# A change to a kernel

A Trainium2 kernel in raw Bass. Each change is traced through the code before it is run; then its result is given, and at the end why.

## The inputs

From the reference program:

~~~python
D_MODEL = 1024
BATCH = 1
SEQ = 512
DEPTH = 2
GRID_W = 64
CTX_LEN = 256
HEAD_DIM = 64
A_HEADS = D_MODEL // 128
A_KV_HEADS = A_HEADS // 4
A_GROUP = A_HEADS // A_KV_HEADS
B_HEADS = D_MODEL // 256
B_VDIM = 2 * HEAD_DIM
A_WIDTH = A_HEADS * HEAD_DIM
B_WIDTH = B_HEADS * B_VDIM
D_MIX = A_WIDTH + B_WIDTH
A_Q = A_HEADS * HEAD_DIM
A_KV = A_KV_HEADS * HEAD_DIM
B_QK = B_HEADS * 2 * HEAD_DIM
B_V = B_HEADS * B_VDIM
COL_SIZES = (A_Q, A_KV, A_KV, B_QK, B_QK, B_V)
D_IN = sum(COL_SIZES)
D_FF = ((8 * D_MODEL // 3 + 127) // 128) * 128
CONV_W = 3
Q_BLOCK = 128
ROPE_THETA = 10000.0
EPS = 1e-6
kernel_name = "hybrid_gqa_diffattn_convffn_dit"
_drawn_inputs = setup_inputs
def setup_inputs(seed: int = 0) -> dict:
    key = jax.random.key(seed)
    ks = jax.random.split(key, 24)
    f32 = jnp.float32
    nrm = lambda k, shape, s: jax.random.normal(k, shape, f32) * s
    return {
        "x": nrm(ks[0], (BATCH, SEQ, D_MODEL), 1.0),
        "c": nrm(ks[1], (BATCH, D_MODEL), 1.0),
        "ctx": nrm(ks[2], (BATCH, CTX_LEN, D_MODEL), 1.0),
        "c_ctx": nrm(ks[3], (D_MODEL,), 1.0),
        "w_ada": nrm(ks[4], (DEPTH, D_MODEL, 6 * D_MODEL), 0.3 * D_MODEL ** -0.5),
        "b_ada": nrm(ks[5], (DEPTH, 6 * D_MODEL), 0.02),
        "g_attn": 1.0 + nrm(ks[6], (DEPTH, D_MODEL), 0.02),
        "w_in": nrm(ks[7], (DEPTH, D_MODEL, D_IN), D_MODEL ** -0.5),
        "g_qa": 1.0 + nrm(ks[8], (DEPTH, HEAD_DIM), 0.02),
        "g_ka": 1.0 + nrm(ks[9], (DEPTH, HEAD_DIM), 0.02),
        "lam_q1": nrm(ks[10], (DEPTH, HEAD_DIM), 0.1),
        "lam_k1": nrm(ks[11], (DEPTH, HEAD_DIM), 0.1),
        "lam_q2": nrm(ks[12], (DEPTH, HEAD_DIM), 0.1),
        "lam_k2": nrm(ks[13], (DEPTH, HEAD_DIM), 0.1),
        "g_sub": 1.0 + nrm(ks[14], (DEPTH, B_VDIM), 0.02),
        "w_o": nrm(ks[15], (DEPTH, D_MIX, D_MODEL), D_MIX ** -0.5),
        "g_ffn": 1.0 + nrm(ks[16], (DEPTH, D_MODEL), 0.02),
        "w_up": nrm(ks[17], (DEPTH, D_MODEL, 2 * D_FF), D_MODEL ** -0.5),
        "conv_w": nrm(ks[18], (DEPTH, CONV_W, 2 * D_FF), CONV_W ** -0.5),
        "conv_b": nrm(ks[19], (DEPTH, 2 * D_FF), 0.02),
        "w_down": nrm(ks[20], (DEPTH, D_FF, D_MODEL), D_FF ** -0.5),
        "g_final": 1.0 + nrm(ks[21], (D_MODEL,), 0.02),
    }
def setup_inputs(seed=0):
    import zlib
    import numpy as np
    out = dict(_drawn_inputs(seed))
    spreads = {}
    factors = {'g_attn': 8.0,
     'g_qa': 8.0,
     'g_ka': 8.0,
     'lam_q1': 8.0,
     'lam_k1': 8.0,
     'lam_q2': 4.483,
     'lam_k2': 3.747,
     'g_sub': 8.0,
     'g_ffn': 8.0,
     'conv_b': 8.0,
     'g_final': 2.742}
    for name, (base, spread) in spreads.items():
        noise = np.random.default_rng([zlib.crc32(name.encode()), seed]).standard_normal(out[name].shape)
        drawn = base * np.exp(spread * noise) if base else spread * noise
        out[name] = __import__('jax').numpy.asarray(drawn.astype(out[name].dtype))
    for name, factor in factors.items():
        out[name] = (out[name] * factor).astype(out[name].dtype)
    return out
~~~

## The kernel

This version passes the check below. Parts that the changes do not touch are left out, as marked.

~~~python
import math
from contextlib import ExitStack
import concourse.bass as bass
from concourse import mybir
D = 1024
DEPTH = 2
SEQ, CTX = 512, 256
TOK = SEQ + CTX
GRID_W = 64
P = 128
HD = 64
KT = D // P
# ... lines 13 to 23 left out
LAYER_UNITS = IN_TILES + KT + 2 * FF_TILES + len(PARTS) * KT
N_UNITS = DEPTH * LAYER_UNITS
RAW, RING = 2, 4
# ... lines 27 to 40 left out
TAIL = 4
# ... lines 42 to 45 left out
FIRST_OUT = [4, 2]
# ... lines 47 to 63 left out
def unit0(l):
    return l * LAYER_UNITS
def in_unit(l, u):
    return unit0(l) + u
def wo_unit(l):
    return unit0(l) + IN_TILES
def half_unit(l, d, second):
    return wo_unit(l) + (RING + d // 2 if second else (d - FIRST_OUT[l]) // 2 % RING)
def part_tiles(l):
    return range(FIRST_OUT[l], KT)
def up_unit(l, part):
    return wo_unit(l) + KT + sum(2 * n + KT for n in PARTS[:part])
def down_unit(l, part):
    return up_unit(l, part) + 2 * PARTS[part]
# ... lines 78 to 97 left out
def mixing_plan(l, counts):
# ... lines 99 to 113 left out
    for n, it in enumerate(items):
# ... lines 115 to 123 left out
    units = [dict(u=u, c=in_unit(l, u), what=unit_kind(u), groups=unit_groups(l, u), banks=unit_banks(u))
             for u in range(IN_TILES)]
# ... lines 126 to 181 left out
        before = rope_free.get(u < 12)
# ... lines 183 to 197 left out
    def weights(c):
        u = c - RING - unit0(l)
# ... lines 200 to 208 left out
    for u in range(B_TILE):
        y = units[u]
        project(y)
        weights(unit0(l) + u + RING)
# ... lines 213 to 266 left out
    def b_unit(u):
        y = units[u]
        project(y)
        weights(unit0(l) + u + RING)
# ... lines 271 to 278 left out
    def home(y):
# ... lines 280 to 282 left out
        elif b == 1:
# ... lines 284 to 406 left out
    for it in items:
# ... lines 408 to 433 left out
    for d in part_tiles(l):
        u = half_unit(l, d, False) - wo_unit(l)
# ... lines 436 to 440 left out
        if d % 2:
            c = wo_unit(l) + RING + u
            wh = op("ACT", "WH", 1.06, 700 + d, [x["last"]], c=c, P=x["last"])
            wl = op("POOL", "WL", 2.45, 700 + d, [wh], c=c, WH=wh)
            if l == 0:
                op("SP", "LU", .1, 0, [wl], c=c + RAW)
# ... lines 447 to 454 left out
    for d in range(1, FIRST_OUT[l], 2):
        unit_job[half_unit(l, d, False) - wo_unit(l)] = n_part[0] + d + 1
# ... lines 457 to 497 left out
def backbone(nc, x_in, cc_in, small_in, lam_in, tab_in, sel_in, first_in, ada_in, w_in, out, x_spill, c_spill):
# ... lines 499 to 572 left out
    part_o = place("part_o", [P, KT - min(FIRST_OUT), TOK], f32, R_H)
# ... lines 574 to 578 left out
    w_raw = place("w_raw", [P, RAW, UNIT], f32, R_W)
# ... lines 580 to 622 left out
    with ctx:
# ... lines 624 to 644 left out
        w_lo_done = sem("w_lo_done")
# ... lines 646 to 735 left out
        def wait_unit(e, c, i=0):
# ... lines 737 to 739 left out
            elif r < IN_TILES + RING:
                e.wait_ge(part_done, parts_before(l) + plans[l]["unit_job"][r - IN_TILES])
            elif r < IN_TILES + KT:
                wait_tile(e, wo_unit(l) + 2 * (r - IN_TILES - RING) + 1)
# ... lines 744 to 747 left out
        def parts_before(l):
            return sum(p["parts"] + FIRST_OUT[p["l"]] for p in plans[:l])
# ... lines 750 to 776 left out
        def squares_base(j):
            return 0 if j == 0 else KT + (KT + TAIL) * (j - 1)
# ... lines 779 to 786 left out
        def tile_out(l, c, g):
            t0, t1 = token_groups(l)[g]
            if l == DEPTH - 1 and c - up_unit(l, 0) < RING - 1:
# ... lines 790 to 807 left out
        def _(sp):
            def load_unit(c, i=0, first=False):
                if not first:
                    sp.wait_ge(w_lo_done, 4 * i + (c - RAW + 1))
                sp.dma_start(w_raw[:, c % RAW, :], w_in[4 * i + c, :, :]).then_inc(w_loaded[c % RAW], 16)
# ... lines 813 to 819 left out
            def units(a, b):
                for c, n, turns in unit_runs(a, b):
                    if turns > 1:
                        with sp.Fori(0, turns) as i:
                            for j in range(n):
                                load_unit(c + j, i)
                    else:
                        for j in range(n):
                            load_unit(c + j)
# ... lines 829 to 832 left out
            for g in range(n_first):
                if g == n_first - 2:
                    for n in range(RAW):
# ... lines 836 to 840 left out
            for n in range(RAW, RING):
# ... lines 842 to 858 left out
            units(2 * RING, wo_unit(0) + RING + RAW)
# ... lines 860 to 874 left out
            next_unit = wo_unit(0) + RING + RAW + (KT - FIRST_OUT[0]) // 2
            n = MID_EARLY
            for ahead in (MID_EARLY + MID_LATE[0] + MID_SLOTS, MID_EARLY + sum(MID_LATE[:2]) + MID_SLOTS, MID_END - MID_ADA):
                while n < min(ahead, MID_END - MID_ADA):
                    load_mid(n)
                    n += 1
                load_unit(next_unit)
                next_unit += 1
            sp.wait_ge(pv_done, plans[0]["items"][-1]["V"][-1]["no"])
            sp.dma_start(c_bc[:, :, :], c_spill).then_inc(c_loaded, 16)
            for c in range(next_unit, up_unit(0, 0) + RING):
                load_unit(c)
            a = 5 * KT
            for part, n in enumerate(PARTS):
                u = up_unit(0, part) + RING
                with sp.Fori(0, n // 2) as i:
                    for j in (0, 2):
                        for unit in (u + j, u + j + 1):
                            load_unit(unit, i)
                        per_pair = ADA_PER_PAIR[part]
                        for tile in range(a + j // 2 * per_pair, a + (j // 2 + 1) * per_pair):
                            load_ada(tile, i, turn=2 * per_pair)
                a += n * ADA_PER_PAIR[part]
                u = down_unit(0, part) + RING
                for j in range(KT):
                    load_unit(u + j)
                    if j < ADA_IN_DOWN[part]:
                        load_ada(a)
                        a += 1
            assert a == DEPTH * N_ADA
            u = unit0(1) + RING
            units(u, u + RAW)
            load_sel(1)
            units(u + RAW, N_UNITS)
        @block.gpsimd
        def _(pool):
            def split_unit(c, i=0):
                pool.wait_ge(w_hi_done, 4 * i + (c + 1))
                nc.gpsimd.tensor_tensor(w_lo[:, c % RING, :], w_raw[:, c % RAW, :],
                                        w_hi[:, c % RING, :].bitcast(f32), ALU.subtract).then_inc(w_lo_done, 1)
            def units(a, b):
                for c, n, turns in unit_runs(a, b):
                    if turns > 1:
                        with pool.Fori(0, turns) as i:
                            for j in range(n):
                                split_unit(c + j, i)
                    else:
                        for j in range(n):
                            split_unit(c + j)
            def mixing(plan):
                for x in plan["order"]["POOL"]:
                    if x["kind"] == "WL":
                        split_unit(x["c"])
                    elif x["kind"] == "R1":
                        y = x["y"]
                        home = y["u"] >= 12
                        pool.wait_ge(proj_copied, y["EV"][0]["no"])
                        if x["before"]:
                            pool.wait_ge(roped_done, x["before"]["no"])
                        elif y["temps"]:
                            for done in scores_done:
                                pool.wait_ge(done, y["temps"]["no"])
                        nc.gpsimd.tensor_tensor(straight[home][:, :], raw_of(y)[:, 0:SEQ], tabs[:, 0, :], ALU.mult) \
                            .then_inc(straight_done, 1)
                    elif x["kind"] == "R2":
                        y = x["y"]
                        home = y["u"] >= 12
                        pool.wait_ge(swapped_done, y["SH"]["no"])
                        nc.gpsimd.tensor_tensor(swapped[home][:, :], swapped[home][:, :], tabs[:, 1, :], ALU.mult) \
                            .then_inc(swapped_scaled, 1)
                    else:
                        it = x["it"]
                        k = it["k1"] - it["k0"]
                        pool.wait_ge(recip_done, x["RC"]["no"])
                        buf = p_sb[:, it["slots"][x["lane"]], 0:k]
                        r = x["r"]
                        nc.gpsimd.tensor_tensor(buf, buf, ri[:, r:r + 1].broadcast_to([P, k]),
                                                ALU.mult).then_inc(scaled_done, 1)
            pool.wait_ge(w_lo_done, RAW)
            for n in range(RAW, RING):
# ... lines 955 to 964 stand in the diff
                for k, (bank, col) in enumerate(pieces):
                    r = n_r[:, cols + k:cols + k + 1].broadcast_to([P, P])
                    pe.wait_ge(scales_done, stat_index(s) + 1)
                    nc.tensor.matmul(ps[:, bank, col:col + P], r, ident, start=True, stop=True).then_inc(spread_done, 1)
            def first_norm_stats():
                pe.wait_ge(sqsum_done, KT)
                for t in range(n_tiles(norms[0])):
                    mm = nc.tensor.matmul(ps[:, 5, t:t + 1], sqsum[:, t * P:(t + 1) * P], ones[:, 0:1],
                                          start=True, stop=True)
                mm.then_inc(ss_done, 1)
            def first_norm_spread():
                spread_stats(("norm", 0, 0), 0, [(6 + t // 4, (t % 4) * P) for t in range(n_tiles(norms[0]))])
            def part_stats(j, i):
                _, t0, t1 = parts_of(j)[i]
                bank = stats_at(j, i)
                pe.wait_ge(sqsum_done, squares_base(j) + KT + i * TAIL)
                for n, t in enumerate(range(t0, t1, P)):
                    mm = nc.tensor.matmul(ps[:, bank, n:n + 1], sqsum[:, t:t + P], ones[:, 0:1],
                                          start=True, stop=True)
                mm.then_inc(ss_done, 1)
            def part_spread(j, i):
                _, t0, t1 = parts_of(j)[i]
                spread_stats(("norm", j, i), t0 // P, [(spread_at(j, i), n * P) for n in range((t1 - t0) // P)])
            def tail_units(c, kn, moving, j):
                l = (j - 1) // 2
                for i, (g, t0, t1) in enumerate(parts_of(j)):
                    for n in range(TAIL):
                        if i == 0:
                            pe.wait_ge(w_lo_done, (c + n if moving else half_unit(l, KT - TAIL + n, True)) + 1)
                            pe.wait_ge(bank_read, evac_index(c + n) - 3)
                        for k in range(kn):
                            if moving:
                                w = ((c + n) % RING, slice(k * P, (k + 1) * P))
                                lhs = (w_hi[:, w[0], w[1]], w_lo[:, w[0], w[1]])
                                rhs = (moving[0][:, k, t0:t1], moving[1][:, k, t0:t1])
                            else:
                                lhs, rhs = half_weights(l, KT - TAIL + n, k, True), half_output(k, True, t0, t1)
                            mm = three(ps[:, bank_of(c + n) + i, 0:t1 - t0], lhs, rhs, k == 0, k == kn - 1)
                        mm.then_inc(unit_done if i else tail_done, 1)
                        if i == 1 and n == 0:
                            part_stats(j, 0)
                        if i == 1 and n == 1:
                            part_spread(j, 0)
            def three(out, lhs, rhs, first, last):
                (lh, ll), (rh, rl_) = lhs, rhs
                nc.tensor.matmul(out, lh, rh, start=first, stop=False)
                nc.tensor.matmul(out, lh, rl_, start=False, stop=False)
                return nc.tensor.matmul(out, ll, rh, start=False, stop=last)
            def first_tiles(l):
                units = plans[l]["units"][:FIRST_TILES]
                for y in units:
                    pe.wait_ge(w_lo_done, y["c"] + 1)
                if l > 0:
                    for i, (g, t0, t1) in enumerate(parts_of(2 * l)):
                        if i == 1:
                            pe.wait_ge(bank_read, evac_index(units[0]["c"] - 1) + 1)
                        for k in range(KT):
                            pe.wait_ge(h_lo_done, h_no(2 * l, k, i) + 1)
                            for y in units:
                                w = (y["c"] % RING, slice(k * P, (k + 1) * P))
                                mm = three(ps[:, y["banks"][g], 0:t1 - t0], (w_hi[:, w[0], w[1]], w_lo[:, w[0], w[1]]),
                                           (h_hi[:, k, t0:t1], h_lo[:, k, t0:t1]), k == 0, k == KT - 1)
                                if k == KT - 1:
                                    mm.then_inc(proj_done, 1)
                            if i == 0 and k == STATS_AT:
                                part_stats(2 * l, 1)
                            if i == 0 and k == SPREAD_AT:
                                part_spread(2 * l, 1)
                    return
                for k in range(KT):
                    pe.wait_ge(h_lo_done, h_no(0, k, 1) + 1)
                    for y in units:
                        for g, (t0, t1) in enumerate(y["groups"]):
                            w = (y["c"] % RING, slice(k * P, (k + 1) * P))
                            mm = three(ps[:, y["banks"][g], 0:t1 - t0], (w_hi[:, w[0], w[1]], w_lo[:, w[0], w[1]]),
                                       (h_hi[:, k, t0:t1], h_lo[:, k, t0:t1]), k == 0, k == KT - 1)
                            if k == KT - 1:
                                mm.then_inc(proj_done, 1)
            def mixing(plan):
                l, units = plan["l"], plan["units"]
# ... lines 1045 to 1052 left out
                def project(x):
                    y, g = x["y"], x["g"]
                    t0, t1 = y["groups"][g]
                    if x["start"]:
                        pe.wait_ge(w_lo_done, y["c"] + 1)
# ... lines 1058 to 1158 left out
                def output_early(x):
# ... lines 1160 to 1162 left out
                    if x["first"]:
                        pe.wait_ge(w_lo_done, c + 1)
# ... lines 1165 to 1173 left out
                for x in plan["order"]["PE"]:
                    if x["kind"] == "WA":
                        output_early(x)
                    elif x["kind"] == "P":
                        project(x)
                    elif x["kind"] == "ST":
                        head_squares(x)
                    elif x["kind"] == "SP":
                        head_factors(x)
                    elif x["kind"] == "VT":
                        turn_values(x)
                    elif x["kind"] == "S":
                        scores(x)
                    elif x["kind"] == "T":
# ... lines 1188 to 1190 left out
            def sub_stats(l):
# ... lines 1192 to 1201 left out
                for b in range(B_HEADS):
# ... lines 1203 to 1205 left out
                    if FIRST_OUT[l] > 2:
                        output_part(l, 2, False, [b])
                if FIRST_OUT[l] > 2:
                    pe.wait_ge(o_normed, sub_sq[l] + B_HEADS)
                    output_part(l, 3, False)
            def output_part(l, d, second, ks=range(PART_A)):
                groups = token_groups(l)
                c = half_unit(l, d, second)
                pe.wait_ge(w_lo_done, c + 1)
                for k in ks:
# ... lines 1216 to 1219 left out
                    for g, (t0, t1) in enumerate(groups):
                        mm = three(ps[:, bank_of(wo_unit(l) + d) + g, 0:t1 - t0], half_weights(l, d, k, second),
                                   half_output(k, second, t0, t1), k == 0 and (not second or d >= FIRST_OUT[l]),
# ... lines 1223 to 1233 left out
            def feature_unit(c, i, groups, kn, moving, wait_bank):
                pe.wait_ge(w_lo_done, 4 * i + (c + 1))
# ... lines 1236 to 1244 left out
            def first_units(c, n, norm):
                for j in range(n):
                    pe.wait_ge(w_lo_done, c + j + 1)
                    pe.wait_ge(tail_read, TAIL * (norm - 1) + j + 1)
# ... lines 1249 to 1293 left out
            def down_start(c, groups, n, pair_end):
                for ks in (range(n - 2), range(n - 2, n)):
                    pe.wait_ge(a_lo_done, pair_end - n + ks[-1] + 1)
                    for j in range(2):
                        if ks[0] == 0:
                            pe.wait_ge(w_lo_done, c + j + 1)
# ... lines 1300 to 1309 left out
            for l in range(DEPTH):
# ... lines 1311 to 1317 left out
                first = wo_unit(l)
                for d in range(KT - TAIL):
                    output_part(l, d, True)
                tail_units(first + KT - TAIL, PART_A, None, 2 * l + 1)
                for part, n in enumerate(PARTS):
                    turns, c = n // 2, up_unit(l, part)
# ... lines 1324 to 1334 left out
                    for j in range(2, KT - TAIL if last else KT):
                        feature_unit(c + j, 0, groups, n, (a_hi, a_lo), True)
                    if last:
                        tail_units(c + KT - TAIL, n, (a_hi, a_lo), 2 * l + 2)
# ... lines 1339 to 1342 left out
        def _(act):
            A = nc.scalar.activation
            step = Steps(act, act_step)
            def unit_hi(c, i=0):
                if c >= RING:
                    wait_unit(act, c - RING, i)
                act.wait_ge(w_loaded[c % RAW], 32 * i + 16 * (c // RAW + 1))
                A(w_hi[:, c % RING, :], w_raw[:, c % RAW, :], ACT.Copy).then_inc(w_hi_done, 1)
# ... lines 1351 to 1383 left out
            def first_norm_hi():
# ... lines 1385 to 1387 left out
                for n in range(RAW):
# ... lines 1389 to 1395 left out
                for n in range(RAW, RING):
# ... lines 1397 to 1400 left out
            def tail_hi(c, j):
                final = j == len(norms) - 1
                def unit_and_square(n):
                    if c + n + RING < N_UNITS and j % 2 == 0:
                        unit_hi(c + n + RING)
                    if j % 2 and n % 2:
                        unit_hi(c + KT - TAIL + RAW + n // 2)
                    act.wait_ge(bank_read, evac_index(c + n) + 1)
                    square_part(j, 1, n)
                for n in range(TAIL):
                    act.wait_ge(tail_read, TAIL * (j - 1) + n + 1)
# ... lines 1412 to 1417 left out
                for n in range(2, TAIL):
                    if not final:
# ... lines 1420 to 1422 left out
                if not final:
                    for k in range(2 * (TAIL - 2), KT):
                        part_hi(j, 0, k)
                part_sd(j, 1)
                if not final:
# ... lines 1428 to 1435 left out
            def square_part(j, i, n):
                _, t0, t1 = parts_of(j)[i]
                d = KT - TAIL + n
                square_x(d, j, t0, t1, squares_base(j) + d + i * TAIL)
            def mixing(plan):
                l, units = plan["l"], plan["units"]
                groups = token_groups(l)
                def evacuate(x):
# ... lines 1444 to 1454 left out
                    elif y["u"] >= B_TILE:
# ... lines 1456 to 1500 left out
                def exponentials(x):
# ... lines 1502 to 1510 left out
                    else:
# ... lines 1512 to 1515 left out
                        elif it["n"] == 1:
# ... lines 1517 to 1522 left out
                def turned_hi(x):
# ... lines 1524 to 1528 left out
                    elif l == 0:
# ... lines 1530 to 1532 left out
                def output(x):
# ... lines 1534 to 1539 left out
                    else:
                        if it["j"] < 2:
                            act.wait_ge(roped_done, units[11]["AD"]["no"])
                        elif it["j"] == 2:
# ... lines 1544 to 1554 left out
                def part_out_copy(x):
# ... lines 1556 to 1561 left out
                    A(part_o[:, d - FIRST_OUT[l], t0:t1], ps[:, 7, 0:t1 - t0], ACT.Identity, bias=zero[:, :],
                      scale=mod[:, x["g"], gate:gate + 1]).then_inc(part_copied, 1)
                for x in plan["order"]["ACT"]:
# ... lines 1565 to 1567 left out
                    elif kind == "OH":
                        early_hi(x)
                    elif kind == "EA":
                        part_out_copy(x)
                    elif kind == "SD":
# ... lines 1573 to 1575 left out
                    elif kind == "EV":
                        evacuate(x)
                    elif kind == "SQ":
                        square(x)
                    elif kind == "HI":
                        high(x)
                    elif kind == "VH":
                        values_hi(x)
                    elif kind == "EX":
                        exponentials(x)
                    elif kind == "HT":
# ... lines 1587 to 1606 left out
            for l in range(DEPTH):
# ... lines 1608 to 1629 left out
                for c in range(wo_unit(l) + RING + (KT - FIRST_OUT[l]) // 2, wo_unit(l) + RING + KT // 2 - (FIRST_OUT[l] > 2)):
# ... lines 1631 to 1634 left out
                if FIRST_OUT[l] > 2:
                    unit_hi(wo_unit(l) + 2 * RING - 1)
                for d in range(KT - TAIL):
                    act.wait_ge(bank_read, evac_index(wo_unit(l) + d) + 1)
                    square_x(d, 2 * l + 1, 0, T, squares_base(2 * l + 1) + d)
                    if d % 2:
                        unit_hi(up_unit(l, 0) + d // 2)
                tail_hi(wo_unit(l) + KT - TAIL, 2 * l + 1)
                for part, n in enumerate(PARTS):
                    pair0 = l * FF_TILES + sum(PARTS[:part])
                    A(act_scrap[:, :], sm[:, 0:1], ACT.Silu)
                    def pairs(i, s=0, part=part, pair0=pair0, groups=groups, T=T, l=l):
                        for half in range(2 * s, 2 * s + 2):
                            for gv, buf in enumerate((conv_g, conv_v)):
                                c = up_unit(l, part) + 2 * half + gv
# ... lines 1650 to 1658 left out
                            act.wait_ge(bank_read, 4 * i + (evac_index(up_unit(l, part) + 2 * half) + 1))
# ... lines 1660 to 1669 left out
                    for d in range(KT - TAIL if last_part else KT):
                        c = down_unit(l, part) + d
                        if c + RING < N_UNITS:
# ... lines 1673 to 1676 left out
                tail_hi(down_unit(l, len(PARTS) - 1) + KT - TAIL, 2 * l + 2)
# ... lines 1678 to 1685 left out
        def _(dve):
# ... lines 1687 to 1722 left out
            def split_unit(c):
                dve.wait_ge(w_hi_done, c + 1)
                V.tensor_tensor(w_lo[:, c % RING, :], w_raw[:, c % RAW, :], w_hi[:, c % RING, :].bitcast(f32),
                                ALU.subtract).then_inc(w_lo_done, 1)
# ... lines 1727 to 1747 left out
            def first_units_lo():
                for c in range(RAW):
                    dve.wait_ge(w_hi_done, c + 1)
                    V.tensor_tensor(w_lo[:, c, :], w_raw[:, c, :], w_hi[:, c, :].bitcast(f32), ALU.subtract) \
                        .then_inc(w_lo_done, 1)
            def norm_gains(gs, scale_at, gain, streams=2):
                for s in range(streams):
                    step(V.scalar_tensor_tensor(gs[:, s, :], mod[:, s, scale_at:scale_at + KT], 1.0,
                                                sm[:, gain:gain + KT], ALU.add, ALU.mult))
            def stats_scales(s, at, cols):
                dve.wait_ge(sd_done, stat_index(s) + 1)
                V.reciprocal(n_r[:, at:at + cols], n_sd[:, at:at + cols]).then_inc(scales_done, 1)
            def add_squares(d, t0, t1, n):
                dve.wait_ge(sq_done, n + 1)
                if d > 0:
                    dve.wait_ge(sqsum_done, n)
                    V.tensor_tensor(sqsum[:, t0:t1], sqsum[:, t0:t1], sqt[:, n % 2, t0:t1], ALU.add).then_inc(sqsum_done, 1)
                else:
                    V.tensor_copy(sqsum[:, t0:t1], sqt[:, n % 2, t0:t1]).then_inc(sqsum_done, 1)
            def add_part(j, i, n):
                _, t0, t1 = parts_of(j)[i]
                d = KT - TAIL + n
                add_squares(d, t0, t1, squares_base(j) + d + i * TAIL)
            def part_scales(j, i):
                _, t0, t1 = parts_of(j)[i]
                stats_scales(("norm", j, i), t0 // P, (t1 - t0) // P)
            def part_spread_wait(j, i):
                s = ("norm", j, i)
                dve.wait_ge(spread_done, stat_base(s) + stat_tiles(s))
            def part_scaled(j, i, k):
                g, t0, t1 = parts_of(j)[i]
                if j == len(norms) - 1:
                    scale, dst, done = sm[:, S_GFIN + k:S_GFIN + k + 1], y_sb[:, k, t0:t1], y_done
                else:
                    gs = gs1 if j % 2 == 0 else gs2
                    scale, dst, done = gs[:, g, k:k + 1], ht[:, k % 2, t0:t1], ht_done
                    if k >= 2:
                        dve.wait_ge(h_lo_done, h_no(j, k - 2, i) + 1)
                V.scalar_tensor_tensor(dst, x_sb[:, k, t0:t1], scale, ps[:, spread_at(j, i), 0:t1 - t0],
                                       ALU.mult, ALU.mult).then_inc(done, 1)
            def part_lo(j, i, k):
                g, t0, t1 = parts_of(j)[i]
                l = j // 2
                sh = 0 if j % 2 == 0 else 3 * KT
                dve.wait_ge(h_hi_done, h_no(j, k, i) + 1)
                V.scalar_tensor_tensor(h_lo[:, k, t0:t1], ht[:, k % 2, t0:t1], mod[:, g, l * N_ADA + sh + k:l * N_ADA + sh + k + 1],
                                       h_hi[:, k, t0:t1].bitcast(f32), ALU.add, ALU.subtract).then_inc(h_lo_done, 1)
            def first_norm():
                s = ("norm", 0, 0)
                first_pieces_lo(0)
                stats_scales(s, 0, n_tiles(norms[0]))
                first_pieces_lo(1)
                first_units_lo()
                first_pieces_lo(2)
                first_pieces_lo(3)
                first_modulation()
                dve.wait_ge(spread_done, stat_base(s) + stat_tiles(s))
                for k in range(KT):
                    for i in range(2):
                        part_scaled(0, i, k)
                    if k >= 1:
                        for i in range(2):
                            part_lo(0, i, k - 1)
                for i in range(2):
                    part_lo(0, i, KT - 1)
            def tail(c, gate, j):
                l = (j - 1) // 2
                final = j == len(norms) - 1
                def update_part(i, n):
                    g, t0, t1 = parts_of(j)[i]
                    d = KT - TAIL + n
                    if i == 0:
                        dve.wait_ge(tail_done, TAIL * (j - 1) + n + 1)
                    else:
                        wait_tile(dve, c + n)
                    xs = x_sb[:, d, t0:t1]
                    V.scalar_tensor_tensor(xs, ps[:, bank_of(c + n) + i, 0:t1 - t0],
                                           mod[:, g, l * N_ADA + gate + d:l * N_ADA + gate + d + 1],
                                           xs, ALU.mult, ALU.add).then_inc(bank_read if i else tail_read, 1)
                update_part(0, 0)
                for n in range(1, TAIL):
                    update_part(0, n)
                    add_part(j, 0, n - 1)
                add_part(j, 0, TAIL - 1)
                update_part(1, 0)
# ... lines 1833 to 1839 stand in the diff
                        part_scaled(j, 0, k)
                        if k in (2, 5):
                            update_part(1, 2 + k // 3)
                        if k in (3, 6):
# ... lines 1844 to 1849 stand in the diff
                        if k in (1, 3):
                            update_part(1, 2 + k // 2)
                        if k in (2, 4):
# ... lines 1853 to 1858 stand in the diff
                    part_scaled(j, 1, k)
                    if not final:
# ... lines 1861 to 1866 stand in the diff
                    y = x["y"]
                    dve.wait_ge(proj_copied, y["EV"][0]["no"])
                    if x["before"]:
                        dve.wait_ge(roped_done, x["before"]["no"])
                    elif y["temps"]:
                        for done in scores_done:
                            dve.wait_ge(done, y["temps"]["no"])
                    V.stream_shuffle(swapped[y["u"] >= 12][:, :], raw_of(y)[:, 0:SEQ],
                                     list(range(16, 32)) + list(range(16))).then_inc(swapped_done, 1)
                def roped(x):
                    y = x["y"]
                    home = y["u"] >= 12
                    dve.wait_ge(straight_done, y["R1"]["no"])
                    dve.wait_ge(swapped_scaled, y["R2"]["no"])
                    V.tensor_tensor(raw_of(y)[:, 0:SEQ], straight[home][:, :], swapped[home][:, :], ALU.add) \
                        .then_inc(roped_done, 1)
                def normed(x):
                    y = x["y"]
                    dve.wait_ge(head_spread, y["SP"]["no"])
                    dve.wait_ge(roped_done, y["AD"]["no"])
                    dve.wait_ge(proj_copied, y["EV"][-1]["no"])
                    for g, (t0, t1) in enumerate(y["groups"]):
                        ins = V.tensor_tensor(raw_of(y)[:, t0:t1], raw_of(y)[:, t0:t1],
                                              ps[:, y["SP"]["banks"][g], 0:t1 - t0], ALU.mult)
                    ins.then_inc(head_normed, 1)
                def low(x):
                    y = x["y"]
                    n = y["width"]
                    hi, lo = halves_of(y)
                    dve.wait_ge(qk_hi_done, y["HI"]["no"])
                    V.tensor_tensor(lo[:, 0:n], raw_of(y)[:, 0:n], hi[:, 0:n].bitcast(f32), ALU.subtract) \
                        .then_inc(qk_lo_done, 1)
                def values_lo(x):
                    y = x["y"]
                    k0, k1 = x["k0"], x["k1"]
                    dve.wait_ge(v_hi_done, x["VH"]["no"])
                    src = ps[:, x["bank"], 0:(k1 - k0) * P]
                    if y["u"] < B_TILE:
                        hi, lo = va[:, k0:k1, :, 0, :], va[:, k0:k1, :, 1, :]
                        src = src.rearrange("p (k m d) -> p k m d", m=2, d=HD)
                    else:
                        b = (y["u"] - B_TILE) // 3
                        hi, lo = vb_hi[b][:, k0:k1, :], vb_lo[b][:, k0:k1, :]
                        src = src.rearrange("p (k d) -> p k d", d=P)
                    V.tensor_tensor(lo, src, hi.bitcast(f32), ALU.subtract).then_inc(v_lo_done, 1)
                def maximum(x):
                    m, sid, it = x["m"], x["sid"], x["it"]
                    k = it["k1"] - it["k0"]
                    dve.wait_ge(scores_done[m], x["S"]["no"])
                    src = ps[:, 2 * m:2 * m + 2, :].rearrange("p a b -> p (a b)")[:, 0:k]
                    V.tensor_reduce(nb[:, sid % 8:sid % 8 + 1], src, AX.X, ALU.max, negate=True).then_inc(bias_done, 1)
                def reciprocal(x):
                    sid = x["sid"]
                    dve.wait_ge(exp_done, x["EX"]["no"])
                    if x["before"]:
                        dve.wait_ge(scaled_done, x["before"]["no"])
                    V.reciprocal(ri[:, sid % 8:sid % 8 + 1], rs[:, sid % 8:sid % 8 + 1]).then_inc(recip_done, 1)
                def combine(x):
                    it, sid = x["it"], x["sid"]
                    k = it["k1"] - it["k0"]
                    c = slice(sid % 8, sid % 8 + 1)
                    dve.wait_ge(recip_done, x["RC"]["no"])
                    dve.wait_ge(exp_done, x["S"]["EX"][0]["no"])
                    step(V.tensor_scalar(rl[:, c], ri[:, c], nlam[:, l:l + 1], sum_col(it, x["S"]["qt"]), ALU.mult, ALU.mult))
                    buf = p_sb[:, it["slots"][x["lane"]], 0:k]
                    V.scalar_tensor_tensor(buf, ptmp[x["tmp"]][:, 0:k], rl[:, c], buf, ALU.mult, ALU.add) \
                        .then_inc(probs_done, 1)
                def turned_lo(x):
                    tid, n = x["tid"], x["it"]["cols"]
                    hi, lo = pt_hi[tid % TURNS], pt_lo[tid % TURNS]
                    dve.wait_ge(pt_hi_done, x["HT"]["no"])
                    V.tensor_tensor(lo[:, 0:n], ps[:, 4 + tid % TURNS, 0:n], hi[:, 0:n].bitcast(f32), ALU.subtract) \
                        .then_inc(pt_lo_done, 1)
                def output_add(x):
                    it, n = x["it"], x["it"]["cols"]
                    dve.wait_ge(o_copied, it["OC"]["no"])
                    r = slice(HD * (it["j"] % 2), HD * (it["j"] % 2) + HD)
                    dst = o_sb[r, it["j"] // 2:it["j"] // 2 + 3:2, it["t0"]:it["t1"]]
                    V.tensor_tensor(dst, ps[HD:P, 6, 0:n].rearrange("p (m t) -> p m t", m=2), dst, ALU.add) \
                        .then_inc(o_added, 1)
# ... lines 1947 to 1953 left out
                for x in plan["order"]["DVE"]:
# ... lines 1955 to 1959 left out
                    elif kind == "gate":
                        add_bias(2 * KT, 3 * KT)
                        V.memset(act_scrap[:, :], 0.0).then_inc(gate_ready, 1)
                    elif kind == "OL":
                        early_lo(x)
                    elif kind == "AS":
                        ada_stream(x["c"], x["s"])
                    elif kind == "SR":
                        dve.wait_ge(head_sd_done, plan["SD"]["no"])
                        V.reciprocal(head_r[:, :], head_r[:, :]).then_inc(head_r_done, 1)
                    elif kind == "SH":
                        swap(x)
                    elif kind == "AD":
                        roped(x)
                    elif kind == "FM":
                        normed(x)
                    elif kind == "LO":
                        low(x)
                    elif kind == "VL":
                        values_lo(x)
                    elif kind == "MX":
                        maximum(x)
                    elif kind == "RC":
                        reciprocal(x)
                    elif kind == "CB":
                        combine(x)
                    elif kind == "LOT":
# ... lines 1987 to 2013 left out
            for l in range(DEPTH):
# ... lines 2015 to 2050 left out
                if l == 0:
                    split_unit(wo_unit(l) + 2 * RING - 2)
# ... lines 2053 to 2055 left out
                for d in part_tiles(l):
                    V.tensor_tensor(x_sb[:, d, 0:T], x_sb[:, d, 0:T], part_o[:, d - FIRST_OUT[l], 0:T], ALU.add) \
                        .then_inc(part_added, 1)
                if l == 0:
                    split_unit(wo_unit(l) + 2 * RING - 1)
                    ada_late(2)
                for d in range(KT - TAIL):
                    if d >= FIRST_OUT[l]:
                        dve.wait_ge(part_added, sum(KT - n for n in FIRST_OUT[:l]) + d - FIRST_OUT[l] + 1)
                    update(wo_unit(l) + d, 2 * KT, d)
# ... lines 2066 to 2073 left out
                dve.wait_ge(part_added, sum(KT - n for n in FIRST_OUT[:l + 1]))
                add_squares(KT - TAIL - 1, 0, T, squares_base(2 * l + 1) + KT - TAIL - 1)
                tail(wo_unit(l) + KT - TAIL, 2 * KT, 2 * l + 1)
                for part, n in enumerate(PARTS):
# ... lines 2078 to 2080 left out
                    def pairs(i, s=0, part=part, pair0=pair0, l=l, groups=groups, T=T, ada0=ada0,
                              per_pair=per_pair):
                        for half in range(2 * s, 2 * s + 2):
                            for gv, buf in enumerate((conv_g, conv_v)):
                                c = up_unit(l, part) + 2 * half + gv
# ... lines 2086 to 2133 left out
                    for d in range(KT - TAIL if last else KT):
# ... lines 2135 to 2146 left out
                tail(down_unit(l, len(PARTS) - 1) + KT - TAIL, 5 * KT, 2 * l + 2)
_OUT_SHAPE = (P, KT, SEQ)
def kernel(x, c, ctx, c_ctx, w_ada, b_ada, g_attn, w_in, g_qa, g_ka, lam_q1, lam_k1, lam_q2, lam_k2,
# ... lines 2150 to 2201 left out
    stream = np.zeros((N_UNITS, P, UNIT), f)
    aq, ak, av, bq, bk, bv = 0, 512, 640, 768, 1280, 1792
    for l in range(DEPTH):
# ... lines 2205 to 2209 left out
        stream[unit0(l):unit0(l) + IN_TILES] = tiles(w_in[l][:, np.concatenate(cols)])
# ... lines 2211 to 2216 left out
        for part, n in enumerate(PARTS):
            k0 = sum(PARTS[:part])
            u = up_unit(l, part)
# ... lines 2220 to 2233 left out
~~~

## The check

Each version is built for the chip and then run in the instruction-level simulator with its race detector on. The run must end, and the outputs must be finite and agree with the reference within bounds. A version can fail by a data race, a semaphore race, a deadlock, NaN or inf, wrong values, a read of memory that it has not written, or a refusal by the build. The simulator fills memory that was never written with NaN and refuses most reads of bytes that still belong to an earlier tile. The race detector takes semaphore waits and drains, with what follows from them, as order. Queue order serves between TensorE's matmuls and transposes, except in the row-tile case below; on another engine it does not order a compute instruction's write after an earlier compute instruction's read, whatever the distance. It also counts as data races, when nothing orders them, two engines on one PSUM bank and 32-partition quadrant, reads included; two matmuls from different row tiles of one tiling mode into one bank and quadrant; and two Pool instructions in which different Q7 cores both read or both write the same 16 partitions, the cores being counted from each operand's start partition. A wait on an engine's compute instruction covers its earlier compute instructions. Most reads of SBUF or PSUM bytes last written under another tensor's name are refused, padding included.

## Change 1, to the kernel above

~~~diff
--- before.py
+++ after.py
@@ -955,10 +955,15 @@
                 split_unit(n)
             pool.wait_ge(tab_loaded, 16)
             for l in range(DEPTH):
+                if l:
+                    pool.wait_ge(w_lo_done, unit0(l) + RING)
                 mixing(plans[l])
                 if l == 0:
                     pool.wait_ge(w_lo_done, up_unit(0, 0))
-                units(wo_unit(l) + RING + (KT - FIRST_OUT[l]) // 2 if l else up_unit(0, 0), min(unit0(l + 1) + RING, N_UNITS))
+                u = up_unit(l, 0)
+                units(wo_unit(l) + RING + (KT - FIRST_OUT[l]) // 2 if l else u, u + RAW)
+                pool.wait_ge(w_lo_done, u + RING)
+                units(u + RING, min(unit0(l + 1) + 1, N_UNITS))
         @block.tensor
         def _(pe):
             def spread_stats(s, cols, pieces):
@@ -1833,7 +1838,16 @@
                 part_scales(j, 0)
                 update_part(1, 1)
                 add_part(j, 1, 0)
-                add_part(j, 1, 1)
+                if final:
+                    ahead = []
+                elif j % 2:
+                    ahead = [c + KT - TAIL + RAW, c + KT - TAIL + RAW + 1]
+                else:
+                    ahead = [c + RING + n for n in range(1, RING)]
+                if ahead:
+                    split_unit(ahead[0])
+                else:
+                    add_part(j, 1, 1)
                 part_spread_wait(j, 0)
                 if final:
                     for k in range(KT):
@@ -1844,6 +1858,7 @@
                             add_part(j, 1, 1 + k // 3)
                 else:
                     part_scaled(j, 0, 0)
+                    add_part(j, 1, 1)
                     for k in range(1, KT):
                         part_scaled(j, 0, k)
                         part_lo(j, 0, k - 1)
@@ -1853,6 +1868,8 @@
                             add_part(j, 1, 1 + k // 2)
                     part_lo(j, 0, KT - 1)
                 part_scales(j, 1)
+                if ahead:
+                    split_unit(ahead[1])
                 part_spread_wait(j, 1)
                 part_scaled(j, 1, 0)
                 for k in range(1, KT):
@@ -1861,6 +1878,8 @@
                         part_lo(j, 1, k - 1)
                 if not final:
                     part_lo(j, 1, KT - 1)
+                if ahead[2:]:
+                    split_unit(ahead[2])
             def mixing(plan):
                 l, units = plan["l"], plan["units"]
                 def swap(x):
~~~

### Trace

1. The hunks, in order.
- Pool, layer 1: a new `pool.wait_ge(w_lo_done, unit0(l) + RING)` before mixing.
- Pool runs: `units(..., u + RAW)`, then a wait for `w_lo_done >= u + RING`, then `units(u + RING, min(unit0(l + 1) + 1, N_UNITS))`. Pool no longer splits up+2 and up+3, nor unit0(l+1)+1 to +3.
- DVE `tail`, hunk 2: builds `ahead` and puts `split_unit(ahead[0])` in place of `add_part(j, 1, 1)`. The final tail keeps the add.
- Hunk 3: `add_part(j, 1, 1)` moves after `part_scaled(j, 0, 0)`.
- Hunk 4: `split_unit(ahead[1])` after `part_scales(j, 1)`.
- Hunk 5: `split_unit(ahead[2])` at the end.
- Touched: `w_raw` (2 slots), `w_hi` and `w_lo` (4 slots), `w_hi_done`, `w_lo_done`, `sqsum`. No new memory.

2. Is every unit split exactly once? For odd j, c = wo+4. `c + KT - TAIL + RAW` is wo+10 = up+2, then up+3. Pool takes up and up+1, waits for the count up+4, and resumes at up+4. For j=2, c = down_last+4 and `c + RING` = unit0(1). DVE takes unit0(1)+1, +2 and +3, and Pool ends with unit0(1). In layer 1 the `min` gives N_UNITS and the final tail has `ahead = []`. The totals match, with no gap and no repeat. `unit_runs` is left out, so how it cuts the run starting at up+4 is not visible.

3. Are the operands legal? The DVE `split_unit` already exists and is used in layer 0. All operands are in SBUF and of the same kind as Pool's, and they are written by the load, ACT and DVE under the same names. This is fine.

4. Can DVE hang at `split_unit(ahead[0])`? With j=1 it waits for `w_hi_done >= up+3`. ACT runs `unit_hi(c + KT - TAIL + RAW + n // 2)` at n=1, which is up+2, ahead of `square_part(j, 1, 1)` in the same function. The old DVE code waited for that square before any `part_scaled(j, 0, 0)`, so ACT reaches it without `ht_done`. `unit_hi(up+2)` waits for unit up-2 = wo+6, through `wait_tile` of wo+2*(6-4)+1 = wo+5. DVE has already waited for that tile in `update_part(1, 1)`. The load of up+2 waits for `w_lo_done >= up+1`, which Pool gives with unit up. No cycle here. For j=2, n=1 gives `unit_hi(unit0(1)+1)`, and the same argument holds.

5. Does the moved `add_part(j, 1, 1)` block ACT? It now follows the first `part_scaled`. ACT's square (1,1) does not depend on it. A later square (1,3) reuses that `sqt` half, and DVE reaches the add with `sq_done`, the first spread and, for `split_unit(ahead[0])`, `w_hi_done` (step 4) as conditions. PE's `part_spread(j, 0)` comes after i=1, n=1 and needs the part 0 scales, already given by `part_scales(j, 0)`. The additions into `sqsum` keep the order (1,0), (1,1), (1,2), (1,3), so the counts in `squares_base(j) + d + i * TAIL` hold.

6. Can `ahead[1]` or `ahead[2]` hang against PE? In layer 1 `first_tiles` waits for `w_lo_done` of the first `FIRST_TILES` units, and only inside it issues `part_spread(2 * l, 1)`. DVE splits unit0(1)+2 before `part_spread_wait(j, 1)` and unit0(1)+3 after it. With FIRST_TILES = 3 PE needs unit0(1)+2, which is available. With 4 it would deadlock. The constant is left out. Two groups per unit take 6 banks for 3 units and leave room for statistics and spread, whereas 4 units would take all 8. `c - up_unit(l, 0) < RING - 1` also speaks of three early units. A hang is not shown.

7. Is ACT's last high half available? For j=2, n=3, the load of unit0(1)+3 waits for `w_lo_done >= unit0(1)+2`, the count after `ahead[0]`, which is already issued. For j=1, n=3, the load of up+3 waits for `w_lo_done >= up+2`. Both can progress.

8. Which increments form those counts? `w_lo_done` is one counter raised by both Pool and DVE, and every wait reads the count c+1 as "units 0..c are split". DVE to Pool is ordered: Pool waits for `u + RING` or `unit0(l) + RING`. The other direction, Pool's up+1 before DVE's up+2, needs its own line. The DVE split waits only for `dve.wait_ge(w_hi_done, c + 1)` with c = up+2.

9. Does that wait imply Pool's up+1? `w_hi_done` = up+3 comes from ACT's `unit_hi(up+2)`. It waits for tile wo+5 on PE and for `w_loaded[(up+2) % 2]`. That load waited for `sp.wait_ge(w_lo_done, 4 * i + (c - RAW + 1))` = up+1, which covers Pool's unit up and not up+1. Before that, ACT issued `unit_hi(up+1)` at d=3, which starts Pool's split of up+1, but nobody collects its end. PE in `tail_units` waits for `half_unit(l, KT - TAIL + n, True) + 1`, at most wo+8 = up. In the tail, up to and in `split_unit(ahead[0])`, DVE waits for `tail_done`, `unit_done`, `sq_done`, `sqsum_done`, `sd_done` and `w_hi_done`, none incremented by Pool. Pool has no other job after mixing.

10. Numbers. Before the two splits the counter stands at up+1. Pool's split of up+1 and DVE's split of up+2 may run together, and either increment can make it up+2. SP's load of up+3 waits for up+2 and overwrites `w_raw[(up+3) % 2]`, the slot of up+1. If DVE's increment comes first, the load overwrites the slot Pool is still reading. In real timing Pool most likely ends first, so the data should stay right, but order must come from waits. The old code had Pool do both units in queue order on one engine, so this ambiguity is new.

11. The same gap occurs again. At j=2, Pool splits unit0(1) while DVE needs only `w_hi_done >= unit0(1)+2` for unit0(1)+1. The load of unit0(1)+2 waits for the count unit0(1)+1, which either can give. At j=3 the pair up+1, up+2 repeats in layer 1. DVE lines 2066 to 2073 and ACT lines 1412 to 1417 are left out; the printed lines show no wait there for Pool's last split.

12. Weighing. Unit coverage, operands and progress hold on the printed lines. The fault met first is at the j=1 tail: two engines increment `w_lo_done` unordered while SP waits for the value between them. The possible overwrite of `w_raw` is its consequence on an unlikely schedule, so a semaphore race is forecast ahead of a data race. The remaining doubt is an unseen wait.

Verdict before the run: it fails with a semaphore race (chance of passing: 21 in 100).

### Result

The version failed with a semaphore race.

~~~text
SemaphoreRace: DVE (I-14316) increments semaphore 127:w_lo_done from 28 to 29 and is not ordered after SP (I-303)'s wait for it >= 28, which can be met by Pool (I-844) (incremented it to 28) and also by this update: on hardware the wait may pass after either.
~~~

## Trying a fix

Step 10 found this fault. With up = 26, DVE's 28-to-29 increment is the split of up+2 and Pool's increment to 28 is up+1; SP's load of 29 waits for 28. A repair can order DVE after Pool; step 11's later pairs share the line.

~~~diff
--- before.py
+++ after.py
@@ -1846,4 +1846,5 @@
                     ahead = [c + RING + n for n in range(1, RING)]
                 if ahead:
+                    dve.wait_ge(w_lo_done, ahead[0])
                     split_unit(ahead[0])
                 else:
~~~

DVE now waits for 28 in the first tail, so its increment to 29 follows Pool's increment that SP counted; the other two tails use the same line. The later DVE splits follow in queue order, and Pool resumes only after its own waits. The new risk is a cycle through Pool: its awaited split needs high halves that ACT likely makes earlier, without this DVE split. A fault elsewhere in left-out lines, such as the reuse of sqt, remains possible. Chance of passing: 83 in 100.

The patched version passed the check.

The run confirms that the added wait removes the reported race and that no deadlock, wrong value or second fault was behind it; the patched version was not run on a chip. It cures the fault: Pool's increment now comes before DVE's at all three tails. It gives up the overlap of `split_unit(ahead[0])` with Pool's preceding split. By the printed lines, the same wait in ACT's `tail_hi`, before the high half of that unit, would also serve; that form was not run, and part of `tail_hi` is left out.

## Why change 1 failed

The deciding rule is the message's: a wait for a count must not be one that either of two unordered increments can meet. DVE's increment would be safe if ordered after SP's wait or after Pool's increment that the wait counted, and it was ordered after neither. Before the change, Pool split both units, one after the other.

A chip could be harmed. The Trainium skill's architecture overview says that engines are independent and meet only through semaphores. An early count lets the load overwrite `w_raw` slot 1 while Pool still reads it. Pool probably finishes first in practice; the damage is not run.

The trace in hindsight. The forecast was right. Steps 8 to 10 decided it, and they hold. Step 6 rested on the unprinted `FIRST_TILES` and a bank guess, step 2 left the cut by `unit_runs` open, and step 11 left DVE and ACT lines open. The message settles that no hidden wait orders the j=1 pair. The pass of the patched version shows that neither of the first two doubts hides a failure. The j=2 and j=3 cases in step 11 were not reported; the repair's wait covers both.

To carry over. When part of a stream of numbered jobs moves to a second engine that raises the same semaphore, check at each handover, in both directions, that the new engine's first increment is ordered after the old one's last increment, or after every wait that counts that last increment. A direct wait is one way to get this order. A wait on the job's input may cover only an earlier increment.
